# A change to a kernel

A Trainium2 kernel in raw Bass. Each change is traced through the code before it is run; then its result is given, and at the end why.

## The inputs

From the reference program:

~~~python
D_MODEL = 1024
BATCH = 1
SEQ = 512
DEPTH = 1
D_FF = 2816
A_WIDTH = 512
A_GROUPS = 8
A_GROUP_DIM = A_WIDTH // A_GROUPS
CHUNK = 128
B_HEADS = 8
B_QK_DIM = 64
B_V_DIM = 2 * B_QK_DIM
B_WIDTH = B_HEADS * B_V_DIM
ROPE_THETA = 500000.0
ROT_DIM = B_QK_DIM // 4
Q_BLOCK = 128
NORM_EPS = 1e-6
LN_EPS = 1e-5
COL_SIZES = (D_MODEL, D_MODEL, 2 * A_WIDTH,
             B_HEADS * 2 * B_QK_DIM, B_HEADS * 2 * B_QK_DIM, B_WIDTH)
IN_COLS = sum(COL_SIZES)
COL_SPLITS = tuple(int(c) for c in np.cumsum(COL_SIZES)[:-1])
_first_inputs = first_inputs
_narrow_inputs = first_inputs
D_SSM = 512
SSM_GROUP = 16
N_SSM_GROUPS = D_SSM // SSM_GROUP
SSM_STATE = 64
D_ATTN = D_MODEL - D_SSM
HEAD_DIM = 64
N_Q_HEADS = D_ATTN // HEAD_DIM
N_KV_HEADS = 2
Q_PER_KV = N_Q_HEADS // N_KV_HEADS
KV_DIM = N_KV_HEADS * HEAD_DIM
D_IN = D_SSM + D_ATTN + 2 * KV_DIM
WINDOW = 128
BLOCK = 128
N_BUCKETS = 32
MAX_DISTANCE = 128
CONV_WIDTH = 3
N_MOD = 6
EPS = 1e-6
NEG_INF = -1e30
def setup_inputs(seed=0):
    out = dict(first_inputs(seed))
    for name, value in second_inputs(seed + 1).items():
        if name != "x":
            out[name + "_2"] = value
    return out
def setup_inputs(seed=0):
    import zlib
    import numpy as np
    out = dict(_drawn_inputs(seed))
    spreads = {}
    factors = {'a_ln_gain': 4.415,
     'a_ln_bias': 4.485,
     'b_lambda_q1': 53.12,
     'norm1_w_2': 4.799,
     'lam_re_2': 64.0,
     'lam_im_2': 38.496,
     'log_dt_2': 45.56,
     'ssm_b_re_2': 48.976,
     'ssm_b_im_2': 52.64,
     'ssm_c_re_2': 53.52,
     'ssm_c_im_2': 51.296,
     'b_glu_2': 8.0,
     'q_norm_w_2': 8.0,
     'k_norm_w_2': 8.0,
     'sinks_2': 189.535,
     'out_norm_ssm_2': 6.604,
     'out_norm_attn_2': 6.439,
     'norm2_w_2': 4.353,
     'conv_b_2': 8.0}
    for name, (base, spread) in spreads.items():
        noise = np.random.default_rng([zlib.crc32(name.encode()), seed]).standard_normal(out[name].shape)
        drawn = base * np.exp(spread * noise) if base else spread * noise
        out[name] = jnp.asarray(drawn.astype(out[name].dtype))
    for name, factor in factors.items():
        out[name] = (out[name] * factor).astype(out[name].dtype)
    return out
~~~

## The kernel

This version passes the check below. Parts that the changes do not touch are left out, as marked.

~~~python
import itertools
import math
from contextlib import ExitStack
import numpy as np
import concourse.bass as bass
from concourse import mybir
F32 = mybir.dt.float32
F32R = mybir.dt.float32r
BF16 = mybir.dt.bfloat16
I32 = mybir.dt.int32
ALU = mybir.AluOpType
ACT = mybir.ActivationFunctionType
AX = mybir.AxisListType
P = 128
T = 512
# ... lines 16 to 28 left out
NS = 16
SG = 16
# ... lines 31 to 44 left out
CHUNK = 8
NC = T // CHUNK
NPOW = CHUNK + 1
QUAD = NS // 4
# ... lines 49 to 89 left out
        self.engine, self.semaphore, self.n = engine, semaphore, 0
# ... lines 91 to 94 left out
def build(nc, inp, rel_onehot, out):
    def col_major(w):
        return w.rearrange("l (k p) n -> p (l k) n", p=P)
    rot_dram = nc.dram_tensor("rotations", (P, 2, NS * NC), F32).ap()
    wb_dram = nc.dram_tensor("chunk_inputs", (P, NS, 2, 2, P // 2), F32).ap()
    ca_dram = nc.dram_tensor("chunk_outputs", (P, NS, 2, P), F32).ap()
    kernels_dram = nc.dram_tensor("chunk_kernels_in_rows", (P, NS, 2, P), F32).ap()
    tz_dram = nc.dram_tensor("chunk_kernels", (SG, NS, 2, CHUNK * SHIFT), F32).ap()
    band_dram = nc.dram_tensor("band", (NQ, P, BAND), F32)
    with ExitStack() as ctx:
# ... lines 105 to 107 left out
        def S(name):
            if name not in sems:
                sems[name] = ctx.enter_context(nc.semaphore(name))
            return sems[name]
# ... lines 112 to 158 left out
        h_hi, h_lo, tz, ca_out = overlay(
            2 * KD,
            (0, "h_hi", [P, KD, T], F32R), (KD, "h_lo", [P, KD, T], F32R),
            (0, "tz", [P, NS, 2, P], F32), (KD, "ca_out", [P, NS, 2, P], F32),
        )
        sb("h_area", [P, 2 * KD * T])
        (hid_hi, hid_lo, x_in, rows, oh, rel, gain_row, band, zero, bb, rot_ti, cc, powers, b_in, powers_back, c_in, angles8, wb_out,
         ca, wb_in, g_out, sines8, mod_acc, mod_raw) = overlay(
            2 * KF,
            (0, "hid_hi", [P, KF, T], F32R), (KF, "hid_lo", [P, KF, T], F32R),
            (0, "x_in", [P, TB, D], F32), (8, "rows", [P, 3, P], F32), (9, "oh", [33, BAND], F32),
            (10, "rel", [33, NQ], F32), (11, "gain_row", [2 * KD, P], F32), (BESIDE + 3, "band_row", [NQ, BAND], F32),
            (BESIDE, "zero", [P, ZEROS], F32),
            (BESIDE, "bb", [P, 2, NS, SG], F32), (BESIDE, "rot_ti", [P, NPOW + NC], I32), (BESIDE + 1, "cc", [P, 2, NS, SG], F32),
            (BESIDE + 2, "powers", [P, T], F32), (BESIDE + 3, "b_in", [P, 2, NS, SG], F32), (BESIDE + 3, "powers_back", [P, T], F32),
            (BESIDE + 4, "c_in", [P, 2, 4, 2, QK], F32), (BESIDE + 4, "angles8", [P, 2, NS // 2, NC], F32),
            (BESIDE + 4, "wb_out", [P, 2, 2, 2, P], F32),
            (KF + BESIDE, "ca", [P, 2, 2, 2, NPOW * SG], F32), (KF + BESIDE + 3, "wb_in", [P, 2, 2, 2, P], F32),
            (KF + BESIDE + 5, "g_out", [P, 2, P], F32), (14, "sines8", [P, 2, NS // 2, NC], F32),
# ... lines 178 to 192 left out
        (u2t, scan_t, ys, q2T, k2T, v2, wb, gate, uc, oc, rotc, yat, bias, q_sq, k_sq, pT, prob,
         z_hi, z_lo, yat_sq, ys_sq) = overlay(
            2 * KF,
            (0, "u2t", [P, NS, 2, TB, SG], F32), (12, "scan_t", [P, 4, NS // 2, NC], F32), (16, "ys", [P, 4, T], F32),
            (4, "q2T", [P, 4, T], F32), (8, "k2T", [P, NKV, T], F32), (10, "v2", [P, TB, NKV, QK], F32),
            (12, "wb", [P, NS, 2, 2, P // 2], F32), (12, "gate", [P, 4, T], F32),
            (20, "uc", [P, NS, 2, NC], F32), (20, "oc", [P, 4, T], F32), (24, "rotc", [P, 2, NS, NC], F32),
# ... lines 200 to 206 left out
        rot_t = powers[:, 3 * NS * NPOW:3 * NS * NPOW + NPOW + NC]
# ... lines 208 to 212 left out
        def u2_bank(b):
            return B[(4, 5, 6, 4)[b]]
        def u_bank(q):
            return B[(5, 6, 5, 5)[q]]
        def input_bank(half, part):
            return B[((6, 4), (5, 6))[half][part]]
        def chunk_bank(q):
            return B[(4, 7, 4, 5)[q]]
# ... lines 221 to 237 left out
        HALF = [slice(c * T // 2, (c + 1) * T // 2) for c in range(2)]
# ... lines 239 to 285 left out
        MIX2_PARTS = (("q2", 0, 2, 4), ("kv2", 2, 1, 4), ("u2", 3, 2, 4), ("glu", 5, 1, 4), ("w_out2", 6, 4, 8))
        PART = {name: (MIX + first, panels, outs) for name, first, panels, outs in MIX_PARTS}
# ... lines 288 to 319 left out
        def load_row(eng, name):
# ... lines 321 to 325 left out
            elif source.shape[1] != P:
                for c in range(4):
                    eng.dma_start(rows[at + 4 * c:at + 4 * c + 4, tile, :].rearrange("j (t p) -> j t p", t=2),
                                  source[8 * c:8 * c + 8].rearrange("(t j) p -> j t p", t=2)).then_inc(S("rows_landed"), 16)
                return
            eng.dma_start(rows[at:at + n, tile, :], source).then_inc(S("rows_landed"), 16)
        block = ctx.enter_context(nc.Block())
        @block.sync
        def _(sp):
            def load(n, source, k, c):
                if isinstance(n, int):
                    if n >= 2:
                        sp.wait_ge(S("w_split"), n - 1)
                else:
                    sp.wait_ge(S("w_split"), n[0] - 1)
                i = n if isinstance(n, int) else n[1]
                sp.dma_start(panel(w_raw, i, k, c), source).then_inc(S(f"w_landed{i % 2}"), 16)
            def load_parameters():
                for name in ROWS:
                    if name not in EARLY_ROWS:
                        load_row(sp, name)
                sp.dma_start(rel[0:32, :], inp["rel_bias_2"]).then_inc(S("rel_landed"), 16)
                sp.dma_start(oh[:], rel_onehot).then_inc(S("rel_landed"), 16)
            def load_spread():
                for tile, names in ((gains, ("b_q_norm", "b_k_norm", "q_norm_w_2", "k_norm_w_2")),
                                    (lam_in, ("b_lambda_q1", "b_lambda_k1", "b_lambda_q2", "b_lambda_k2"))):
                    for i, name in enumerate(names):
                        sp.dma_start(tile[:, i, :], inp[name][0].partition_broadcast(P)).then_inc(S("spread_landed"), 16)
                sp.dma_start(sink[:], inp["sinks_2"][0].partition_broadcast(P)).then_inc(S("spread_landed"), 16)
                sp.dma_start(log_dt[:], inp["log_dt_2"][0].partition_broadcast(P)).then_inc(S("spread_landed"), 16)
                for half in range(2):
                    sp.dma_start(s5[64 * half:64 * half + SG, 21:23, :].rearrange("h two n -> h (two n)"),
                                 inp["ssm_d_2"].rearrange("o (g h) -> h (o g)", h=SG), allow_slow_non_contiguous=True).then_inc(S("spread_landed"), 16)
                sp.dma_start(pos_i[:], inp["positions"].rearrange("o (b p) -> p (o b)", p=P),
                             allow_slow_non_contiguous=True).then_inc(S("spread_landed"), 16)
            def load_ffn(name, gate, up, gate_col, up_col, down):
# ... lines 362 to 364 left out
                if base == 0:
                    first_panel = panel(w_raw, 0, KD, PC)
                    sp.dma_start(first_panel[:, 0:KD // 2], gate_v[:, 0:KD // 2, 0:PC]).then_inc(S("w0_tables_landed"), 16)
                    sp.dma_start(first_panel[:, KD // 2:], gate_v[:, KD // 2:, 0:PC]).then_inc(S("w_landed0"), 16)
# ... lines 369 to 375 left out
                with sp.Fori(first, GU_STEPS) as i:
# ... lines 377 to 379 left out
                with sp.Fori(0, 2) as j:
# ... lines 381 to 387 left out
                    load(base + half, w[:, 4 * half:4 * half + 4, at:at + T], 4, T)
            def load_features(name, w, at, first=0, end=None):
                base, panels, _ = PART[name]
                for i in range(first, end or panels):
                    load(base + i, w[:, :, at + i * PC:at + (i + 1) * PC], KD, PC)
            x_v = inp["x"].rearrange("o (b p) d -> p (o b) d", p=P)
            for q in range(D // PC):
                sp.dma_start(x_in[:, :, q * PC:(q + 1) * PC], x_v[:, :, q * PC:(q + 1) * PC]).then_inc(S(f"x_landed{q}"), 16)
            load_ffn("ffn1", inp["ffn1_w_gate"], inp["ffn1_w_up"], 0, 0, inp["ffn1_w_down"])
            w_in = col_major(inp["w_in"])
            load_tokens("v_gm", w_in, W_IN_COL["v_gm"])
            load_features("u_gm", w_in, 2 * D)
            for name in ("qk0", "qk1", "qk2", "v0", "qk3", "v1"):
                load_tokens(name, w_in, W_IN_COL[name])
            load_features("g_a", w_in, 0)
            for i in range(2):
                load(PART["a_proj"][0] + i, col_major(inp["a_w_proj"])[:, :, i * T:(i + 1) * T], 4, T)
            load_features("g_b", w_in, D)
            load_features("b_proj", col_major(inp["b_w_proj"]), 0)
            load_features("w_out", col_major(inp["w_out"]), 0)
            load_ffn("ffn2", inp["ffn2_w_gate"], inp["ffn2_w_up"], 0, 0, inp["ffn2_w_down"])
# ... lines 409 to 422 stand in the diff
            out_v = out.rearrange("o (b p) d -> p (o b) d", p=P)
            for b in range(TB):
                for half in range(2):
                    sp.wait_ge(S(f"out_turned{half}"), b + 1)
                sp.dma_start(out_v[:, b, :], x_in[:, b, :]).then_inc(S("out_stored"), 16)
            sp.wait_ge(S("out_stored"), 16 * TB)
        @block.gpsimd
        def _(pool):
            done = Steps(pool, S("pool_done"))
            done(pool.memset(ones[:], 1.0))
            done(pool.memset(ident[:], 0.0))
            done(pool.memset(causal[:], 0.0))
            done(pool.affine_select(out=ident[:], in_=ident[:], compare_op=ALU.not_equal, fill=1.0, base=0,
                                    pattern=[[-1, P]], channel_multiplier=1))
            done(pool.affine_select(out=causal[:], in_=causal[:], compare_op=ALU.is_ge, fill=NEG, base=0,
                                    pattern=[[-1, P]], channel_multiplier=1))
            pool.memset(rel[32:33, :], 1.0).then_inc(S("consts_made"), 1)
            pool.wait_ge(S("consts_made"), 1)
            for i, source in enumerate((ident, causal)):
                pool.tensor_copy(mask_parts[:, i, :], source[:]).then_inc(S("consts_made"), 1)
            wm = col_major(inp["w_mod_2"])
# ... lines 444 to 502 left out
            def s5_times():
                done(pool.iota(rot_ti[:, 0:NPOW], pattern=[[1, NPOW]], base=0, channel_multiplier=0))
                done(pool.iota(rot_ti[:, NPOW:], pattern=[[CHUNK, NC]], base=0, channel_multiplier=0))
# ... lines 506 to 516 left out
            for t in range(2):
                for a in range(CHUNK):
                    late, b = divmod(a, TB)
                    at = 64 * t + SG * b
                    pool.dma_start(kernels_dram[at:at + SG, :, late, :], tz_dram[:, :, t, 2 * P * a:2 * P * a + P]).then_inc(S("kernels_stored"), 16)
# ... lines 522 to 527 left out
        def _(act):
            done = Steps(act, S("act_done"))
            def split(n, i=None):
                if i is None:
                    if n >= END:
                        return
                    i = n
                    act.wait_ge(S(f"w_landed{i % 2}"), 16 * (n // 2 + 1))
                    if n >= 2:
                        act.wait_ge(S("pe_done"), used(n - 2))
                else:
                    act.wait_ge(S(f"w_landed{i % 2}"), (n - (i % 2)) * 8 + 16)
                    act.wait_ge(S("pe_done"), (n - 2) * 4 + 4)
                act.copy(w_hi[i % 2][:], w_raw[i % 2][:]).then_inc(S("w_hi_done"), 1)
# ... lines 542 to 553 left out
            def norm_cast(name, hi=h_hi, shift=None, ks=None):
                for k in range(NORM_PARTS[name][0]) if ks is None else ks:
                    act.wait_ge(S("norm_h"), NORM_H[name] + k + 1)
                    source = tmp[:, 2 + k % 4, :]
                    if shift is None:
                        act.copy(hi[:, k, :], source).then_inc(S("norm_hi"), 1)
                    else:
                        act.activation(hi[:, k, :], source, ACT.Identity, bias=shift(k)).then_inc(S("norm_hi"), 1)
            def half_square(before, k, halves):
                wait_x(act, before, k, halves[-1])
                at = slice(HALF[halves[0]].start, HALF[halves[-1]].stop)
# ... lines 565 to 589 left out
            def stored(i, r):
# ... lines 591 to 593 left out
                act.copy(wb_out[:, r], B[(4, 7)[r]][:].rearrange("p (s w c) -> p s w c", s=2, w=2)).then_inc(S("wb_turned"), 1)
                act.wait_ge(S("wb_turned"), pair(i, r) + 1)
                for half in range(2):
                    for t in range(2):
                        act.dma_start(wb_dram[64 * t:64 * t + 64, 2 * pair(i, r):2 * pair(i, r) + 2, :, half, :],
                                      wb_out[64 * half:64 * half + 64, r, :, :, 64 * t:64 * t + 64]).then_inc(S(f"pair_stored{r}"), 16)
                act.wait_ge(S("g_read"), 8 * pair(i, r) + 8)
                for half in range(2):
                    for s in range(2):
                        own = slice(64 * half + 32 * s, 64 * half + 32 * s + SG)
                        rows_v = tz_dram[:, 2 * pair(i, r) + s, half, :]
                        act.dma_start(rows_v.rearrange("h (a c) -> h a c", a=CHUNK)[:, :, 0:P],
                                      g_out[own, r].unsqueeze(1).to_broadcast([SG, CHUNK, P])).then_inc(S(f"pair_stored{r}"), 16)
            def swiglu(name):
                base = BASE[name]
                for start, stop, _, extra in PHASES[name]:
# ... lines 610 to 620 left out
                    with act.Fori(start, stop) as i:
# ... lines 622 to 626 left out
                        for t in range(2):
                            act.wait_ge(S("hid"), i * 2 + (HID[name] + t + 3))
                            act.copy(hid_hi[:, bass.ds(i * 2 + t, 1), :], tmp[:, 2 + t:3 + t, :]).then_inc(S("hid_hi"), 1)
# ... lines 630 to 634 left out
                    if extra == 3:
                        act.wait_ge(S("angles_made"), 4)
                        for a in range(CHUNK):
                            ins = act.copy(pw_back[:, :, :, a], pw[:, :, :, CHUNK - 1 - a])
# ... lines 639 to 653 left out
            act.wait_ge(S("w0_tables_landed"), 16)
            act.copy(w_hi[0][:, 0:PANEL // 2], w_raw[0][:, 0:PANEL // 2]).then_inc(S("w0_begun"), 1)
            act.wait_ge(S("w_landed0"), 16)
            act.copy(w_hi[0][:, PANEL // 2:], w_raw[0][:, PANEL // 2:]).then_inc(S("w_hi_done"), 1)
# ... lines 658 to 705 left out
            def turned(j):
                dst = (qT, kT)[j // 2]
                for f in range(4):
                    act.wait_ge(S("qk_t"), 4 * j + f + 1)
                    act.copy(dst[:, 4 * (j % 2) + f, :], B[4 + f][:]).then_inc(S("qk_t_out"), 1)
            def queries_keys(j):
# ... lines 712 to 715 left out
                if j == 2:
                    for f in range(4):
                        act.wait_ge(S("ya_h"), 2 * f + 2)
                        act.copy(ya_hi[:, f, :], tmp[:, 4 + f % 2, :]).then_inc(S("ya_hi_out"), 1)
# ... lines 720 to 733 left out
            for f in range(2):
                act.wait_ge(S("ws_t"), f + 1)
                act.copy(wsT[:, 4 * f:4 * f + 4, :], B[6 + f][:].rearrange("p (g t) -> p g t", g=4)).then_inc(S("ws_t_out"), 1)
# ... lines 737 to 766 left out
            def a_turned(u):
# ... lines 768 to 771 left out
                act.copy(aT[:, u % 2, :keys], B[6][:, :keys]).then_inc(S("at_t_out"), 1)
            def o_out(u):
                h, i = UNITS[u]
                act.wait_ge(S("at_pv"), u + 1)
                done(act.copy(o_of(h)[:, i, :], B[7][:, 0:P]))
# ... lines 777 to 795 left out
            for h in range(HEADS):
                act.wait_ge(S("yb_h"), h + 1)
                act.copy(yb_hi[:, h, :], tmp[:, h % 4, :]).then_inc(S("yb_hi_out"), 1)
# ... lines 799 to 807 left out
            def m_hi_out(t):
                act.wait_ge(S("m_h"), t + 1)
                act.copy(m_hi[:, t, :], tmp[:, t % 4, :]).then_inc(S("m_hi_out"), 1)
# ... lines 811 to 832 left out
            for b in range(TB):
                act.wait_ge(S("pe_done"), used(n + 1, b + 1))
                act.copy(q2_raw[:, b, :], B[b][:]).then_inc(S("q2_out"), 1)
                act.activation(q_sq[:, b, :], B[b][:], ACT.Square).then_inc(S("q2_out"), 1)
            act.wait_ge(S("qk2_ssq"), 1)
            act.activation(stat[:, 0:32], stat[:, 0:32], ACT.Sqrt, scale=1.0 / QK, bias=eps_col).then_inc(S("qk2_root"), 1)
            split(n + 3)
            for b in range(TB):
                act.wait_ge(S("pe_done"), used(n + 2, b + 1))
                act.copy(k2_raw[:, b, :], B[b][:, 0:NKV * QK]).then_inc(S("kv2_out"), 1)
                act.copy(v2[:, b], B[b][:, NKV * QK:2 * NKV * QK].rearrange("p (n d) -> p n d", n=NKV)).then_inc(S("kv2_out"), 1)
            act.wait_ge(S("kv2_out"), 2 * TB)
            act.activation(k_sq[:], k2_raw[:], ACT.Square).then_inc(S("k2_sq"), 1)
            split(n + 4)
            act.wait_ge(S("qk2_ssq"), 2)
            act.activation(stat[:, 32:40], stat[:, 32:40], ACT.Sqrt, scale=1.0 / QK, bias=eps_col).then_inc(S("qk2_root"), 1)
            for f in range(6):
                act.wait_ge(S("qk2_t"), f + 1)
                if f < 4:
                    act.copy(q2T[:, f, :], B[f][:]).then_inc(S("qk2_t_out"), 1)
                else:
                    act.copy(k2T[:, f - 4, :], B[f - 2][:]).then_inc(S("qk2_t_out"), 1)
# ... lines 855 to 863 stand in the diff
            def chunk_out(q):
                act.wait_ge(S("o_made"), q + 1)
                act.copy(oc[:, q, :].rearrange("p (a j h) -> p j a h", a=CHUNK, j=4),
                         chunk_bank(q)[:].rearrange("p (j a h) -> p j a h", j=4, a=CHUNK)).then_inc(S("o_out"), 1)
            def sw_exp(u):
                b, n = SW_UNITS[u]
                lo = P if b == 0 else 0
                act.wait_ge(S("sw_max"), u + 1)
                for h in range(4):
                    p = prob[:, u % 2, h, lo:]
                    act.activation(p, p, ACT.Exp, bias=sw_cols(48, u)[:, h:h + 1], accum_out=sw_cols(56, u)[:, h:h + 1]).then_inc(S("sw_exp"), 1)
                act.activation(sw_cols(64, u), sw_cols(64, u), ACT.Exp).then_inc(S("sw_exp"), 1)
            def sw_scaled(u):
                act.wait_ge(S("sw_p"), u + 1)
                for h in range(4):
                    p = prob[:, u % 2, h, :]
                    act.activation(p, p, ACT.Identity, scale=sw_cols(80, u)[:, h:h + 1]).then_inc(S("sw_exp"), 1)
            def sw_turned(u):
                if u >= 2:
                    act.wait_ge(S("sw_pv"), u - 1)
                for i, kb in enumerate(SW_BLOCKS[u]):
                    act.wait_ge(S("sw_t"), SW_BEFORE[u] + i + 1)
                    act.copy(pT[:, u % 2, kb, :], B[2 * (u % 2) + kb][:]).then_inc(S("sw_t_out"), 1)
            def sw_out(u):
                b, n = SW_UNITS[u]
                act.wait_ge(S("sw_pv"), u + 1)
                act.copy(yat[:, 2 * n:2 * n + 2, b * P:(b + 1) * P], B[7][:, 0:2 * P].rearrange("p (j q) -> p j q", j=2)).then_inc(S("sw_out"), 1)
            def s5_gelu(tiles):
# ... lines 892 to 895 left out
                for t in tiles:
                    act.wait_ge(S("z_out"), t + 1)
                    act.copy(z_hi[:, t, :], ys[:, t, :]).then_inc(S("z_hi_out"), 1)
            def gates(tiles):
                for t in tiles:
                    act.wait_ge(S("pe_done"), used(PART["glu"][0], t + 1))
# ... lines 902 to 918 left out
            split(PART["glu"][0])
# ... lines 920 to 927 left out
            split(PART["glu"][0] + 1)
# ... lines 929 to 956 left out
            split(PART["glu"][0] + 2)
# ... lines 958 to 973 left out
            for part in range(2):
                at = slice(part * PANEL // 2, (part + 1) * PANEL // 2)
                ins = act.copy(w_hi[n % 2][:, at], w_raw[n % 2][:, at])
# ... lines 977 to 981 left out
            with act.Fori(0, GU_STEPS) as i:
# ... lines 983 to 993 left out
                for t in range(2):
                    act.wait_ge(S("hid"), i * 2 + (HID["ffn3"] + t + 3))
                    act.copy(hid_hi[:, bass.ds(i * 2 + t, 1), :], tmp[:, 4 + t:5 + t, :]).then_inc(S("hid_hi"), 1)
            down("ffn3")
            for b in range(TB):
                act.wait_ge(S("out_t"), 2 * b + 2)
                act.copy(x_in[:, b, T:D], B[(2 * b + 1) % 4][:]).then_inc(S("out_turned1"), 1)
        @block.vector
        def _(dve):
            done = Steps(dve, S("dve_done"))
            def split(n, i=None):
                if i is None:
                    if n >= END:
                        return
                    i = n
                dve.wait_ge(S("w_hi_done"), n + 1)
                if not isinstance(n, int) or n:
                    dve.wait_ge(S("w_split"), n)
                s = i % 2
                dve.tensor_tensor(w_lo[s][:], w_raw[s][:], w_hi[s][:].bitcast(F32), ALU.subtract).then_inc(S("w_split"), 1)
# ... lines 1014 to 1081 left out
            def s5_matrices():
# ... lines 1083 to 1091 left out
                for part in range(2):
                    dve.wait_ge(S("c_t"), part + 1)
                    for half in range(2):
                        own = slice(64 * half, 64 * half + 64)
                        c_v = B[4 + part][own].rearrange("p (c n) -> p c n", c=4)[:, :, 64 * half:64 * half + 64]
                        done(dve.tensor_copy(cc[own, part].rearrange("p (c j) h -> p c (j h)", c=4), c_v))
# ... lines 1098 to 1105 left out
            def s5_powers():
# ... lines 1107 to 1112 left out
                for half, s in itertools.product(range(2), range(2)):
                    own, dst = slice(64 * half, 64 * half + SG), slice(64 * half + 32 * s, 64 * half + 32 * s + SG)
                    factors = s5[own, 21:23, :].rearrange("p two n -> p (two n)").rearrange("p (k t j) -> p k t j", k=4, t=2)[:, :, half]
                    shape = [SG, 4, 4, SG]
                    done(dve.tensor_tensor(skip[dst].rearrange("p (k j) h -> p k j h", k=4), ident[own, own].unsqueeze(1).unsqueeze(1).to_broadcast(shape),
# ... lines 1118 to 1127 left out
            def prepared(i, r):
# ... lines 1129 to 1133 left out
                own = slice(2 * pair(i, r), 2 * pair(i, r) + 2)
                for n, d, table, source, dst in ((0, NPOW, pw, cc, ca), (6, CHUNK, pw_back, bb, wb_in)):
                    shape = [P, 2, d, SG]
                    a = [table[:, part, own, :].unsqueeze(3).to_broadcast(shape) for part in range(2)]
                    b = [source[:, part, own, :].unsqueeze(2).to_broadcast(shape) for part in range(2)]
# ... lines 1139 to 1156 left out
            def kernels_read(i):
                dve.wait_ge(S("pair_pe"), pair(i, 1) + 1)
                for r in range(2):
                    if i > MOD_END:
                        dve.wait_ge(S(f"pair_stored{r}"), 128 * (i - MOD_END))
                    for half in range(2):
                        for s in range(2):
                            own = slice(64 * half + 32 * s, 64 * half + 32 * s + SG)
                            g = B[5][own, P * r:P * r + P]
                            dve.tensor_tensor(g_out[own, r, 0:SG], g[:, 0:SG], skip[own, 2 * pair(i, r) + s, :], ALU.add).then_inc(S("g_read"), 1)
                            dve.tensor_copy(g_out[own, r, SG:], g[:, SG:]).then_inc(S("g_read"), 1)
# ... lines 1168 to 1179 left out
            def swiglu(name):
                base = BASE[name]
                setup = (s5_matrices, s5_first_angles, s5_second_angles, s5_powers)
                for start, stop, mods, extra in PHASES[name]:
# ... lines 1184 to 1192 left out
                    with dve.Fori(start, stop) as i:
# ... lines 1194 to 1196 left out
                        elif mods:
# ... lines 1198 to 1237 left out
            def down(name, factor, beside=()):
                base = BASE[name] + 2 * GU_STEPS
                for c in range(DOWN_PANELS):
# ... lines 1241 to 1250 left out
                    elif c % 4 == 3:
# ... lines 1252 to 1326 left out
            def s5_step():
                done(dve.tensor_scalar(lr, cols("lam_re_2"), -1e-4, None, ALU.min))
                for half in range(2):
                    own = slice(64 * half, 64 * half + 64)
                    done(dve.tensor_copy(s5[own, 15, :].rearrange("p (k j) -> p k j", k=4),
                                         log_dt[own].rearrange("p (k t j) -> p k t j", k=4, t=2)[:, :, half]))
# ... lines 1333 to 1562 left out
            p1(0)
            p1(1)
            p1_lo(0)
            half_x2(1, (6, ))
            p1_lo(1)
            half_x2(1, (7, ))
            wait_x(dve, "ffn2", KD - 1)
            p1(2)
            p1(3)
            p1_lo(2)
            p1_lo(3)
            half_root("p1", 1)
            for s in range(4, 2 * KD + 1):
                if s < 2 * KD:
                    p1(s)
                if s > 4:
                    p1_lo(s - 1)
                if s == 12:
                    split(BASE["mix2"] + 1)
            def chunks(half, between=()):
                re, im = (input_bank(half, part)[:].rearrange("p (s c) -> p s c", c=NC) for part in range(2))
# ... lines 1584 to 1592 stand in the diff
                dve.wait_ge(S("scan_in"), 4 * half + 2)
                done(dve.tensor_tensor(t[0], t[0], t[1], ALU.add))
                dve.wait_ge(S("scan_in"), 4 * half + 4)
                done(dve.tensor_tensor(t[2], t[2], t[3], ALU.subtract))
                for u in between:
                    sw_inverse(u)
                for s in range(NS // 2):
                    decay = s5[:, 20, NS // 2 * half + s:NS // 2 * half + s + 1].to_broadcast([P, NC])
                    for i in range(2):
                        dve.tensor_tensor_scan(t[2 * i + 1][:, s], decay, t[2 * i][:, s], 0.0, ALU.mult, ALU.add).then_inc(S("scanned"), 1)
                dve.wait_ge(S("scanned"), NS * (half + 1))
                for part, (first, second, op) in enumerate(((cosine, sine, ALU.subtract), (sine, cosine, ALU.add))):
                    done(dve.tensor_tensor(t[0], t[1], first, ALU.mult))
                    done(dve.tensor_tensor(t[2], t[3], second, ALU.mult))
                    ins = dve.tensor_tensor(state[:, part, own, 1:NC], t[0][:, :, 0:NC - 1], t[2][:, :, 0:NC - 1], op)
                    ins.then_inc(S("scan_out"), 1)
                    dve.wait_ge(S("scan_out"), 2 * half + part + 1)
            n = PART["q2"][0]
            split(n + 2)
            q_v = q2_raw[:].rearrange("p b (h d) -> p (b h) d", d=QK)
            k_v = k2_raw[:].rearrange("p b (h d) -> p (b h) d", d=QK)
# ... lines 1614 to 1657 left out
            def sw_scale(u):
                lo = P if SW_UNITS[u][0] == 0 else 0
                p = prob[:, u % 2, :, lo:]
                sw_inverse(u)
                dve.tensor_tensor(p, p, sw_cols(80, u).unsqueeze(2).to_broadcast([P, 4, 2 * P - lo]), ALU.mult).then_inc(S("sw_p"), 1)
            def z_split(tiles):
                for t in tiles:
                    dve.wait_ge(S("z_hi_out"), t + 1)
                    dve.tensor_tensor(z_lo[:, t, :], ys[:, t, :], z_hi[:, t, :].bitcast(F32), ALU.subtract).then_inc(S("z_split"), 1)
            def sw_last():
                dve.wait_ge(S("sw_t_out"), SW_BEFORE[7])
                dve.wait_ge(S("sw_pv"), 6)
                for kb in SW_BLOCKS[7]:
                    dve.wait_ge(S("sw_t"), SW_BEFORE[7] + kb + 1)
                    dve.tensor_copy(pT[:, 1, kb, :], B[2 + kb][:]).then_inc(S("sw_t_out"), 1)
                for u in (6, 7):
                    b, n = SW_UNITS[u]
                    z_split((u - 4, ))
                    dve.wait_ge(S("sw_pv"), u + 1)
                    dve.tensor_copy(yat[:, 2 * n:2 * n + 2, b * P:(b + 1) * P], B[7][:, 0:2 * P].rearrange("p (j q) -> p j q", j=2)).then_inc(S("sw_out"), 1)
            for u in (0, 2):
                sw_max(u)
                sw_max(u + 1)
                sw_scale(u)
# ... lines 1682 to 1697 stand in the diff
                dve.wait_ge(S("glu_gate"), t + 1)
                dve.tensor_tensor(ys[:, t, :], ys[:, t, :], gate[:, t, :], ALU.mult).then_inc(S("glu_out"), 1)
            norm("pa", yat, lambda k: col("out_norm_attn_2", k), hi=h_hi[:, 4:8], lo=h_lo[:, 4:8], width=T,
                 between={k + 2: lambda k=k: gated(k) for k in range(3)})
            gated(3)
            split(PART["glu"][0] + 2)
            norm("ps", ys, lambda k: col("out_norm_ssm_2", k), hi=h_hi[:, 0:4], lo=h_lo[:, 0:4], width=T)
            n, panels, _ = PART["w_out2"]
            for i in range(panels):
                for t in range(2 * i, min(2 * i + 2, KD - 1)):
                    dve.wait_ge(S("pe_done"), used(n + i, 2 * (t % 2) + 2))
                    dve.scalar_tensor_tensor(x[:, t, :], out2_bank(t)[:], mod[:, 16 + t:17 + t], x[:, t, :],
                                             ALU.mult, ALU.add).then_inc(S("mix2_x"), 1)
                if i < panels - 1:
                    split(n + i + 2)
            def half_x7(c):
                dve.wait_ge(S("pe_done"), used(n + 3, 3 + c))
                dve.scalar_tensor_tensor(x[:, 7, HALF[c]], tile7_bank(c)[:, HALF[c]], mod[:, 23:24], x[:, 7, HALF[c]],
                                         ALU.mult, ALU.add).then_inc(S("mix2_x"), 1)
            p2 = lambda s: half_h("p2", lambda k: gain2[:, 1, k:k + 1], s)
# ... lines 1718 to 1760 left out
        def _(pe):
# ... lines 1762 to 1777 left out
            def token_terms(n, k, c, b, hi, lo, k0=0, own=block_of):
                wh, wl = panel(w_hi, n, k, c), panel(w_lo, n, k, c)
                for i in range(k):
                    yield own(hi[:, k0 + i], b), wh[:, i, :]
                    yield own(hi[:, k0 + i], b), wl[:, i, :]
                    yield own(lo[:, k0 + i], b), wh[:, i, :]
# ... lines 1784 to 1787 left out
            def norm(name, only=None):
# ... lines 1789 to 1792 left out
                for d in range(direct) if only is None else only:
# ... lines 1794 to 1796 left out
                    elif name == "ps":
# ... lines 1798 to 1823 left out
            def by_k(n, banks, hi, lo, wait=None, ks=range(KD), first=0, last=KD - 1, wait_hi=None):
                wh, wl = panel(w_hi, n, KD, PC), panel(w_lo, n, KD, PC)
                for k in ks:
                    if wait_hi:
                        wait_hi(k)
                    for part, terms in enumerate((((wh, hi), (wl, hi)), ((wh, lo),))):
                        if wait and part == (1 if wait_hi else 0):
                            wait(k)
                        for t, bank in enumerate(banks):
                            at = slice(t * P, (t + 1) * P)
# ... lines 1834 to 1887 left out
            def chunk_pair(i, r):
# ... lines 1889 to 1897 left out
                at = slice(P * r, P * r + P)
                for part in range(2):
                    for half in range(2):
                        own = slice(64 * half, 64 * half + 64)
                        for s in range(2):
                            dst = slice(64 * half + 32 * s, 64 * half + 32 * s + SG)
                            mm = pe.matmul(B[5][dst, at], bb[own, part, 2 * pair(i, r) + s, :], ca[own, r, part, s, 0:P],
# ... lines 1905 to 1952 left out
            def first_sums():
                pe.wait_ge(S("rows_landed"), 16 * (len(ROWS) + 6))
                pe.wait_ge(S("x_turned"), KD + 1)
                for tile in range(3):
                    n = ROW_COUNTS[tile]
                    pe.transpose(B[4][:, tile * P:tile * P + n], rows[0:n, tile, :], ident[0:n, 0:n]).then_inc(S("rows_t"), 1)
# ... lines 1959 to 1970 left out
            def tokens(name, before, first=None, own=block_of, between=None, inside=None, bank=lambda b: B[b]):
                n = PART[name][0]
                for half in range(2):
                    pe.wait_ge(S("w_split"), n + half + 1)
                    wh, wl = panel(w_hi, n + half, 4, T), panel(w_lo, n + half, 4, T)
                    if first and half == 0:
                        for k in range(4):
                            for wait, terms in ((ready_hi, ((h_hi, wh), (h_hi, wl))), (ready, ((h_lo, wh),))):
                                wait(first)(k)
                                for b in range(TB):
                                    for i, (h, w) in enumerate(terms):
                                        mm = pe.matmul(bank(b)[:], own(h[:, k], b), w[:, k, :], start=k == 0 and wait is ready_hi and i == 0,
# ... lines 1983 to 1987 left out
                    for b in range(TB):
# ... lines 1989 to 1992 left out
                        mm = stream(bank(b)[:], token_terms(n + half, 4, T, b, h_hi, h_lo, 4 * half, own), 12, half == 0, half == 1)
# ... lines 1994 to 1999 left out
            def features(name, evac, before, hi, lo, wait=None, start=0, bank=bank_of, end=None):
                n, panels, outs = PART[name]
                for t in range(start, end or outs):
# ... lines 2003 to 2007 left out
                    elif before:
# ... lines 2009 to 2012 left out
            def turn(j):
                pe.wait_ge(S("qk_done"), j + 1)
                for f in range(4):
                    if j:
                        pe.wait_ge(S("qk_t_out"), 4 * (j - 1) + f + 1)
                    elif f >= 2:
# ... lines 2019 to 2084 left out
            def scores(u):
# ... lines 2086 to 2095 left out
                for m in range(2):
                    half = slice(64 * m, 64 * m + 64)
# ... lines 2098 to 2178 left out
            def u2_products():
                first = PART["u2"][0]
                for b, half in ((0, 0), (1, 0), (2, 0), (0, 1), (1, 1), (2, 1), (3, 0), (3, 1)):
                    if b == 0:
                        pe.wait_ge(S("w_split"), first + half + 1)
                    if (b, half) == (3, 0):
                        pe.wait_ge(S("u2_out"), 2)
                    for j, (stationary, moving) in enumerate(token_terms(first + half, 4, T, b, h_hi, h_lo, 4 * half, chunk_steps)):
                        mm = pe.matmul(u2_bank(b)[:], stationary, moving, start=half == 0 and j == 0, stop=half == 1 and j == 11)
# ... lines 2188 to 2195 left out
                pe.wait_ge(S("kv2_out"), 2 * TB)
                pe.wait_ge(S("qk2_made"), 1)
                for f in range(4):
                    for b in range(TB):
                        mm = pe.transpose(B[f][:, b * P:(b + 1) * P], q2_raw[:, b, f * P:(f + 1) * P], ident[:])
                    mm.then_inc(S("qk2_t"), 1)
            def turned_keys():
                pe.wait_ge(S("qk2_made"), 2)
                for n in range(NKV):
                    pe.wait_ge(S("qk2_t_out"), n + 3)
                    for b in range(TB):
                        head = k2_raw[:, b, n * QK:(n + 1) * QK]
                        for twice in range(2):
                            mm = pe.matmul(B[2 + n][twice * QK:(twice + 1) * QK, b * P:(b + 1) * P], head, ident[:], start=True, stop=True)
                    mm.then_inc(S("qk2_t"), 1)
            def chunk_turn(q):
                pe.wait_ge(S("u2_out"), 2 * TB)
                if q >= 2:
                    pe.wait_ge(S("u_moved"), (1, 3)[q - 2])
                for j in range(4):
# ... lines 2216 to 2234 stand in the diff
                if u == 0:
                    pe.wait_ge(S("qk2_t_out"), 6)
                if u >= 2:
                    pe.wait_ge(S("sw_t_out"), SW_BEFORE[u - 1])
                for slot in range(2):
                    for odd in range(2):
                        half = slice(64 * odd, 64 * odd + 64)
                        mm = pe.matmul(B[2 * (u % 2) + odd][:, slot * 2 * P + lo:(slot + 1) * 2 * P], q2T[half, 2 * n + slot, b * P:(b + 1) * P],
                                       k2T[half, n, (b - 1) * P + lo:(b + 1) * P], start=True, stop=True)
                        if slot:
                            mm.then_inc(S("sw_s"), 1)
            def sw_turn(u):
                pe.wait_ge(S("sw_p"), u + 1)
                if u in (4, 5):
                    pe.wait_ge(S("sw_exp"), 30 + 4 * (u - 3))
                for kb in SW_BLOCKS[u]:
                    for h in range(4):
                        mm = pe.transpose(B[2 * (u % 2) + kb][:, h * P:(h + 1) * P], prob[:, u % 2, h, kb * P:(kb + 1) * P], ident[:])
                    mm.then_inc(S("sw_t"), 1)
            def sw_values(u):
                b, n = SW_UNITS[u]
                pe.wait_ge(S("sw_t_out"), SW_BEFORE[u + 1])
                if u:
                    pe.wait_ge(S("sw_out"), u)
                if u == 4:
                    pe.wait_ge(S("o_out"), 2)
                for kb in SW_BLOCKS[u]:
                    heads = pT[:, u % 2, kb, :].rearrange("p (j two q) -> p two j q", j=2, two=2)
                    for half in range(2):
# ... lines 2264 to 2286 stand in the diff
                for j in range(4):
                    for part in range(2):
                        for t in range(2):
                            own = slice(64 * t, 64 * t + 64)
                            mm = pe.matmul(chunk_bank(q)[own, j * P:(j + 1) * P], state[own, part, QUAD * q + j, :], ca_out[own, QUAD * q + j, part, :],
                                           start=False, stop=j == 3 and part == 1)
                mm.then_inc(S("o_made"), 1)
            def turn_back(q):
                pe.wait_ge(S("o_out"), q + 1)
                if q == 0:
                    pe.wait_ge(S("scan_in"), 8)
                elif q == 1:
                    pe.wait_ge(S("z_out"), 1)
                for a in range(CHUNK):
                    for t in range(2):
                        own = slice(64 * t, 64 * t + 64)
                        mm = pe.matmul(turned_bank(q)[own, a * NC:(a + 1) * NC],
                                       oc[own, q, a * NC:(a + 1) * NC], ident[own, own],
                                       start=True, stop=True)
                mm.then_inc(S("y_t"), 1)
            def glu(t, ks):
                n = PART["glu"][0]
                wh, wl = panel(w_hi, n, 4, T), panel(w_lo, n, 4, T)
                if ks[0] == 0:
# ... lines 2311 to 2313 left out
                    elif t == 1:
# ... lines 2315 to 2317 left out
                at = slice(t * P, (t + 1) * P)
# ... lines 2319 to 2330 left out
            sw_scores(0)
            sw_scores(1)
            project(26)
            sw_turn(0)
            project(6)
            sw_turn(1)
            sw_scores(2)
            sw_values(0)
            project(6)
            sw_scores(3)
            sw_values(1)
            project(16)
            sw_turn(2)
            chunk_turn(0)
            chunk_turn(1)
            sw_turn(3)
            sw_scores(4)
            sw_values(2)
            sw_scores(5)
            chunk_inputs(0)
# ... lines 2351 to 2370 stand in the diff
            glu(0, (0, 1))
            turn_back(2)
            sw_turn(6)
            turn_back(3)
            sw_turn(7)
            glu(1, (0, 1))
            sw_values(6)
            glu(2, (0, 1))
            sw_values(7)
            glu(0, (2, ))
            glu(1, (2, ))
            norm("pa")
            glu(2, (2, ))
            for t in range(3):
                glu(t, (3, ))
            glu(3, range(4))
            n = PART["w_out2"][0]
            def out2(i, name, ks):
                pe.wait_ge(S("w_split"), n + i + 1)
                by_k(n + i, [out2_bank(2 * i), out2_bank(2 * i + 1)], h_hi, h_lo,
                     lambda k: pe.wait_ge(S("norm_split"), NORM[name] + k % 4 + 1), ks, first=4, last=3)
# ... lines 2392 to 2486 left out
~~~

## The check

Each version is built for the chip and then run in the instruction-level simulator with its race detector on. The run must end, and the outputs must be finite and agree with the reference within bounds. A version can fail by a data race, a semaphore race, a deadlock, NaN or inf, wrong values, a read of memory that it has not written, or a refusal by the build. The simulator fills memory that was never written with NaN and refuses most reads of bytes that still belong to an earlier tile. The race detector takes semaphore waits and drains, with what follows from them, as order. Queue order serves between TensorE's matmuls and transposes, except in the row-tile case below; on another engine it does not order a compute instruction's write after an earlier compute instruction's read, whatever the distance. It also counts as data races, when nothing orders them, two engines on one PSUM bank and 32-partition quadrant, reads included; two matmuls from different row tiles of one tiling mode into one bank and quadrant; and two Pool instructions in which different Q7 cores both read or both write the same 16 partitions, the cores being counted from each operand's start partition. A wait on an engine's compute instruction covers its earlier compute instructions. Most reads of SBUF or PSUM bytes last written under another tensor's name are refused, padding included.

## Change 1, to the kernel above

~~~diff
--- before.py
+++ after.py
@@ -409,14 +409,22 @@
             w_in = col_major(inp["w_in_2"])
             load_tokens("q2", w_in, T)
             wait_x(sp, "ffn2", KD - 1)
-            sp.dma_start(wb[:], wb_dram[:]).then_inc(S("w0_tables_landed"), 16)
+            wb_to, wb_from = (tile[:].rearrange("p (w q s) i l c -> p w q (s i l c)", w=2, q=2) for tile in (wb, wb_dram))
+            sp.dma_start(wb_to[:, :, 0], wb_from[:, :, 0]).then_inc(S("w0_tables_landed"), 16)
+            for rows in range(2):
+                sp.dma_start(wb_to[64 * rows:64 * rows + 64, :, 1],
+                             wb_from[64 - 64 * rows:P - 64 * rows, :, 1]).then_inc(S("w0_tables_landed"), 16)
             sp.dma_start(rotc[:].rearrange("p w s c -> p w (s c)"), rot_dram[:]).then_inc(S("w0_tables_landed"), 16)
             load(PART["kv2"][0], w_in[:, :, 2 * T:2 * T + PC], KD, PC)
             load_tokens("u2", w_in, 0)
             load(PART["glu"][0], col_major(inp["w_glu_2"]), 4, T)
             sp.wait_ge(S("pe_done"), used(PART["u2"][0] + 1))
             sp.wait_ge(S("kernels_stored"), 32 * CHUNK)
-            sp.dma_start(tz[:], kernels_dram[:]).then_inc(S("tz_landed"), 16)
+            tz_to, tz_from = (tile[:].rearrange("p (w q s) l c -> p w q (s l c)", w=2, q=2) for tile in (tz, kernels_dram))
+            sp.dma_start(tz_to[:, :, 0], tz_from[:, :, 0]).then_inc(S("tz_landed"), 16)
+            for rows in range(2):
+                sp.dma_start(tz_to[64 * rows:64 * rows + 64, :, 1],
+                             tz_from[64 - 64 * rows:P - 64 * rows, :, 1]).then_inc(S("tz_landed"), 16)
             sp.dma_start(ca_out[:], ca_dram[:]).then_inc(S("ca_landed"), 16)
             load_features("w_out2", col_major(inp["w_out_2"]), 0)
             load_ffn("ffn3", inp["w_up_2"], inp["w_up_2"], 0, FF, inp["w_down_2"])
@@ -855,9 +863,9 @@
             def u2_moved(b):
                 first = PART["u2"][0]
                 act.wait_ge(S("pe_done"), used(first, b + 1) if b < 3 else used(first + 1))
-                for t in range(2):
-                    act.copy(u2t[:, :, t, b, :].rearrange("p (k j) h -> p k j h", k=4),
-                             u2_bank(b)[:].rearrange("p (k t j h) -> p t k j h", k=4, t=2, j=4)[:, t]).then_inc(S("u2_out"), 1)
+                for rows, blocks in ((0, slice(0, 4, 3)), (1, slice(1, 3))):
+                    act.copy(u2t[:, :, rows, b, :].rearrange("p (w q j) h -> p w q j h", w=2, q=2),
+                             u2_bank(b)[:].rearrange("p (w x j h) -> p w x j h", w=2, x=4, j=4)[:, :, blocks]).then_inc(S("u2_out"), 1)
             def u_moved(q):
                 act.wait_ge(S("u_t"), q + 1)
                 act.copy(uc[:, QUAD * q:QUAD * q + QUAD], u_bank(q)[:].rearrange("p (s c t) -> p s t c", s=QUAD, t=2)).then_inc(S("u_moved"), 1)
@@ -1584,9 +1592,9 @@
                 own = slice(NS // 2 * half, NS // 2 * half + NS // 2)
                 cosine, sine = rotc[:, 0, own], rotc[:, 1, own]
                 t = [scan_t[:, i] for i in range(4)]
-                dve.wait_ge(S("bu"), half + 1)
+                dve.wait_ge(S("bu"), 2 * half + 2)
                 if half == 0:
-                    dve.wait_ge(S("w0_tables_landed"), 48)
+                    dve.wait_ge(S("w0_tables_landed"), 80)
                     done(dve.memset(state[:, :, :, 0:1], 0.0))
                 for i, (a, w) in enumerate(((re, cosine), (im, sine), (im, cosine), (re, sine))):
                     dve.tensor_tensor(t[i], a, w, ALU.mult).then_inc(S("scan_in"), 1)
@@ -1682,16 +1690,16 @@
                 sw_scale(u + 1)
             sw_max(4)
             sw_max(5)
-            split(PART["glu"][0])
             chunks(0, (4, 5))
             chunks(1)
             sw_max(6)
             sw_max(7)
+            split(PART["glu"][0])
             z_split((0, 1))
+            sw_scale(6)
+            sw_scale(7)
             dve.wait_ge(S("sw_out"), 6)
             dve.tensor_tensor(yat_sq[:, :, 0:3 * P], yat[:, :, 0:3 * P], yat[:, :, 0:3 * P], ALU.mult).then_inc(S("yat_squared"), 1)
-            sw_scale(6)
-            sw_scale(7)
             sw_last()
             split(PART["glu"][0] + 1)
             def gated(t):
@@ -2216,19 +2224,22 @@
                     mm = pe.transpose(u_bank(q)[:, j * P:(j + 1) * P], u2t[:, QUAD * q + j].rearrange("p t b h -> p (t b h)"), ident[:])
                 mm.then_inc(S("u_t"), 1)
             def chunk_inputs(half):
-                pe.wait_ge(S("w0_tables_landed"), 48)
+                pe.wait_ge(S("w0_tables_landed"), 80)
                 pe.wait_ge(S("u_moved"), 2 + 2 * half)
                 if half:
                     pe.wait_ge(S("scan_in"), 4)
-                for s in range(NS // 2):
-                    st = NS // 2 * half + s
-                    for part in range(2):
+                for first_part in range(2):
+                    if first_part:
+                        pe.wait_ge(S("bu"), 2 * half + 1)
+                    for s in range(QUAD):
                         for late in range(2):
                             for t in range(2):
-                                own = slice(64 * t, 64 * t + 64)
-                                mm = pe.matmul(input_bank(half, part)[own, s * NC:(s + 1) * NC], wb[own, st, part, late, :],
-                                               uc[own, st, late, :], start=late == 0, stop=late == 1)
-                mm.then_inc(S("bu"), 1)
+                                own, other = slice(64 * t, 64 * t + 64), slice(64 - 64 * t, P - 64 * t)
+                                for j, part, rows in ((s, first_part, own), (QUAD + s, 1 - first_part, other)):
+                                    st = NS // 2 * half + j
+                                    mm = pe.matmul(input_bank(half, part)[rows, j * NC:(j + 1) * NC], wb[own, st, part, late, :],
+                                                   uc[own, st, late, :], start=late == 0, stop=late == 1)
+                    mm.then_inc(S("bu"), 1)
             def sw_scores(u):
                 b, n = SW_UNITS[u]
                 lo = P if b == 0 else 0
@@ -2264,23 +2275,22 @@
                         mm = pe.matmul(B[7][64 * half:64 * half + 64, 0:2 * P].rearrange("p (j q) -> p j q", j=2), v2[:, b - 1 + kb, n, :],
                                        heads[:, half], start=kb == SW_BLOCKS[u][0], stop=kb == SW_BLOCKS[u][-1])
                 mm.then_inc(S("sw_pv"), 1)
-            def within_chunks(q):
-                if q == 0:
-                    pe.wait_ge(S("tz_landed"), 16)
+            def within_chunks(half):
+                if half == 0:
+                    pe.wait_ge(S("tz_landed"), 48)
                     pe.wait_ge(S("scan_in"), 4)
-                elif q == 1:
                     pe.wait_ge(S("sw_out"), 4)
-                elif q == 2:
+                else:
                     pe.wait_ge(S("o_out"), 1)
-                else:
                     pe.wait_ge(S("scan_in"), 8)
                 for j in range(4):
                     for late in range(2):
                         for t in range(2):
-                            own = slice(64 * t, 64 * t + 64)
+                            own, other = slice(64 * t, 64 * t + 64), slice(64 - 64 * t, P - 64 * t)
                             later = P // 2 * late
-                            pe.matmul(chunk_bank(q)[own, j * P + later:(j + 1) * P], uc[own, QUAD * q + j, late, :], tz[own, QUAD * q + j, late, later:],
-                                      start=j == 0 and late == 0, stop=False)
+                            for q, rows in ((2 * half, own), (2 * half + 1, other)):
+                                pe.matmul(chunk_bank(q)[rows, j * P + later:(j + 1) * P], uc[own, QUAD * q + j, late, :],
+                                          tz[own, QUAD * q + j, late, later:], start=j == 0 and late == 0, stop=False)
             def from_states(q):
                 pe.wait_ge(S("ca_landed"), 16)
                 pe.wait_ge(S("scan_out"), 2 * (q // 2) + 2)
@@ -2351,20 +2361,18 @@
             chunk_turn(2)
             sw_values(3)
             chunk_turn(3)
+            chunk_inputs(1)
             within_chunks(0)
-            chunk_inputs(1)
-            within_chunks(1)
             sw_turn(4)
             sw_turn(5)
             from_states(0)
             from_states(1)
             sw_scores(6)
             sw_scores(7)
-            within_chunks(2)
+            within_chunks(1)
             turn_back(0)
             sw_values(4)
             turn_back(1)
-            within_chunks(3)
             sw_values(5)
             from_states(2)
             from_states(3)
~~~

### Trace

1. The hunks in order.
 - sp: `wb` load split into three DMAs (48 on `w0_tables_landed`), and `tz` load split into three (48 on `tz_landed`); quads q=1 of each half arrive with partition halves swapped.
 - act `u2_moved`: the two copies now choose blocks (0,3) and (1,2) of u2_bank.
 - dve `chunks`: `bu` target 2·half+2, tables target 80.
 - dve: `split(glu)` moves after `sw_max(7)`; `sw_scale(6)`/`(7)` move ahead of the `yat_sq` multiply.
 - pe `chunk_inputs`: two passes by `first_part`, row tile and column tile decoupled, `bu` incremented twice.
 - pe `within_chunks(half)`: two quads at once into two banks.
 - pe order: `chunk_inputs(1)` before `within_chunks(0)`, and the later pieces merged.

2. Semaphore counts. Before: `w0_tables_landed` had first panel 16, wb 16, rotc 16 = 48. After: 16 + 3·16 + 16 = 80, and both printed readers wait for 80. The early act wait for 16 comes before any of the new DMAs: they stand behind `wait_x(sp, "ffn2", KD - 1)`. `tz_landed` is 48 and its sole printed reader waits 48. `bu`: half 0 gives 1 and 2, half 1 gives 3 and 4; dve waits 2 and 4. pe waits for `bu` ≥ 2·half+1 between passes, and the waits are exact.

3. DMA shapes. `wb` is [P, NS, 2, 2, 64]; "p (w q s) i l c -> p w q (s i l c)" with w=2, q=2 gives s=4, so run 4·2·2·64=1024 floats, contiguous. `wb_to[:, :, 0]` is [P,2,1024]. For rows=0, destination 0:64 takes source 64:128; for rows=1, 64:128 takes 0:64. Index quads: s index = 8w+4q+s, so q=1 is slots 4-7 and 12-15. All bytes of `wb` are written. `wb_dram` is an `.ap()`, so `[:]` and rearrange hold. `tz` is [P,16,2,128]: run 4·2·128=1024, likewise whole. Loop name `rows` in sp: does it shadow the tile `rows`? Assigning `rows` in the function `_(sp)` makes it local to that function. `load_row` is defined outside `_` and uses the closed-over `rows` of `build`, so it keeps the tile. Within sp's printed body `rows[...]` is not used, and `load_parameters` calls `load_row`. That closes for sp. In act, `rows` is local to `u2_moved`; in pe, `rows` inside `chunk_inputs` and `within_chunks` is local to them, while `first_sums` reads the outer one.

4. `u2_moved`. u2_bank columns are 512 = (w 2, x 4, j 4, h 16). Old: (k 4, t 2, j 4, h 16): group k·8 + t·4 + j; t is the upper or lower row half. x = 2·(k mod 2) + t with w = k div 2, k = 2w+q. Old t=0 takes x=0,2; t=1 takes x=1,3. New rows=0 takes x = 0,3 (slice(0,4,3)), so q=0→t=0 and q=1→t=1; rows=1 takes x=1,2, so q=0→t=1, q=1→t=0. Thus for q=1 quads the halves are swapped in `u2t`, hence in `uc`. This matches the swapped `wb` and `tz`. The output view "p (w q j) h" with w=2,q=2 gives [p,2,2,4,16]; input [p,2,2,4,16] after the block slice. Dims are p plus four free, with the output stepping over t and b: w, q and j share a stride in `u2t` (slot stride 2·TB·SG=128), so w,q,j merge, h separate. The input: w stride 256, x stride 192 or 64, j and h contiguous (64 merged). Is the operand too deep for the engine? Unmerged it is p,w,q,j,h, five with the partition; the old form p,k,j,h was four. The ISA layout is a 4-D tensor of `step_elem`/`num_elem` pairs besides the channel count, by the Trainium skill's SBUF page. The `prob`-style copies here use fewer, but `stored` uses p s w c, and `chunk_inputs`' neighbours show 4 dims. With the merges above the output has two free dims and the input at most three, which fits that layout.

5. The swapped layout through the chunk turn. `chunk_turn` transposes u2t[s] as (t b h) into partitions: t·64 + b·16 + h. `uc[own, st, ...]` rows 64t hold block t; for q=1 quads, rows 0-63 hold half 1. `uc` rearrange "p (s c t) -> p s t c" is unchanged.

6. `chunk_inputs`. For j=s (quad 0): own rows → output own rows, part=first_part. For j=QUAD+s: operand rows own hold data of the other half, output to `other`. Correct pairing: `wb[own]` after the swap holds the source of the other half, and `uc[own]` likewise, output rows `other`. Values agree. Bank pairs: input_bank(0)=B6 (part 0), B4 (part 1). In pass 0: quad 0 to B6, quad 1 to B4. Row tile 0 (t=0): B6 rows 0-63 and B4 rows 64-127. Row tile 64 (t=1): B6 rows 64-127 and B4 rows 0-63. In a bank and quadrant only one row tile writes per pass. Between passes bank B6 rows 64-127 take row tile 0 (quad 1, part 0) where row tile 64 wrote; the `bu` wait orders them by completion. Before the pass, the PSUM skill's rule on row tiles is met.

7. Accumulation bits. Each (j, part, rows) group has late=0 start then late=1, columns disjoint per j. With start per j clearing the whole bank × quadrants' bits: between a group's late 0 and late 1, does another start land in the same bank and quadrants? Order at s: late 0, t 0, both j; late 0, t 1, both; then late 1. At (B6, rows 0-63) only t=0, j=s: one start then its stop. (B6, rows 64-127): t=1, j=s. B4 rows 64-127: t=0; rows 0-63: t=1. One open group each. Closed.

8. Cross-half hazards. chunk_inputs(1) uses B5 (part 0) and B6 (part 1). B6 was read by chunks(0): waits `scan_in` ≥ 4 — the four multiplies. B5: u_bank(0)=B5, u_bank(2)=B5, u_bank(3)=B5; u_moved ≥ 4 covers reads. The prior writers of B5 by transposes are full-row (128), and they completed before act's copies. Chunk_inputs(0) on B4 and B6: B4 was u2_bank(3), read under `u2_out`; B6 was u_bank(1), read under u_moved ≥ 2. Chunk_turn(2),(3) wait on u_moved 1 and 3, into B5. Closed.

9. `within_chunks(0)`: q=0 → B4, q=1 → B7. B4 read by chunks(0), closed by `scan_in` ≥ 4. B7 from sw_values, `sw_out` ≥ 4 covers units 0-3; sw_values(3) precedes. Row tiles: B4 rows 0-63 from t=0; B7 rows 64-127 from t=0; B7 rows 0-63 from t=1. One row tile per bank×quadrant. But earlier B4 writes in pass 1 came from row tile 64 in some rows: ended before `bu`, hence before the dve reads and `scan_in`. For B7 the earlier sw_values are K=128. Start is only j=0, late=0, columns 0:128 written; later j lands on cleared bits. late=1 with j=0 columns 64:128 accumulates. Correct.

10. `from_states` then writes the same banks: `chunk_bank(q)[own, ...]` from `state[own]`, row tile 64t, rows 64t. For q=0 that agrees with step 9's tiles. For q=1 (B7): rows 0-63 now receive row tile 0, after `within_chunks(0)` wrote those rows from row tile 64. Is a completion wait between them? Printed in `from_states`: `ca_landed`, `scan_out` ≥ 2·(q//2)+2, then one elided area (lines up to 2286 are shown in the diff, so its body is complete). `within_chunks` increments nothing: its matmuls have no `then_inc`. Does anything transitive cover it? A wait covers earlier compute instructions of an engine through any later increment on one of its compute instructions: `sw_turn(4)` and `sw_turn(5)` follow `within_chunks(0)` and increment `sw_t`. from_states(0) follows, increments `o_made`, and act's `chunk_out(0)` waits it; but does pe wait for a consequence before from_states(1)? `ca_landed` is a DMA issued long before. `scan_out` ≥ 2 comes from chunks(0) on dve, which needs `bu` 2 and `sw_inverse(4)`/(5) with `sw_exp`; act's sw_exp needs `sw_max`, not sw_turn. sw_turn(4) waits `sw_p` ≥ 5 and `sw_exp` ≥ 34, neither produced from a pe step after within_chunks(0).

11. So for q=1, nothing but pe queue order stands between row tile 64 → B7 rows 0-63 and row tile 0 → B7 rows 0-63. Do the intervening full-row transposes serve as order? sw_turn(4),(5) use all 128 rows into B0-B3, and MATMULs, the TensorE page says, start and complete in program order; yet the check excepts row tiles from queue order. from_states(0) also lies between. 

12. Step 11 needs a correction. Queue order is lost only between different row tiles. Each transpose of `sw_turn(4)` and `sw_turn(5)` spans 128 rows, so it shares rows with row tile 64 before it and row tile 0 after it. That gives the chain `within_chunks(0)` → `sw_turn` → `from_states(1)`, with order at each link. For q=3 (B5), `sw_values(4)` and `sw_values(5)` contract over 128 rows and stand between `within_chunks(1)` and `from_states(3)`. Only the two passes of `chunk_inputs` have nothing of full height between, and there the `bu` wait stands. Whether the detector credits this chain is the residual doubt.

13. `within_chunks(1)`: B4 by `o_out` ≥ 1, B5 by `scan_in` ≥ 8. `turned_bank` is left out; the old code wrote B5 after `turn_back(0)` with only `scan_in` 8, and now writes it before. `uc` and `oc` share area 20: each quad is 512 floats in both, and `chunk_out(q)` writes quad q only after `o_made`, which follows all reads of quad q. Quads 2 and 3 stay intact.

14. Deadlock and dve moves. `bu` 4 comes earlier than before; `within_chunks(0)` needs `sw_out` 4, already wanted by the old `within_chunks(1)` in almost the same place. `split(glu)` still precedes `split(glu+1)`, and `tz` is issued without waiting for it. `sw_scale(6)` and `(7)` now run before the `sw_out` 6 wait, and each needs its own max and exp.

15. Forecast: values agree through the double swap, counts agree, banks are guarded. The riskiest new access is `from_states(1)` into B7 rows 0-63 after row tile 64; the full-height transposes of `sw_turn(4)` and `(5)` order it. A pass is expected, with a data race as the alternative.

Verdict before the run: it passes the check (chance of passing: 66 in 100).

### Result

The version failed with a data race.

~~~text
PsumBankConflict: PSUM bank conflict (core 0): PE WRITE(bank7) and the earlier PE WRITE(bank7) both use PSUM bank 7, partitions 0-31, and nothing orders them: the earlier instruction is PE instruction #6035 and engine PE is only synchronized with PE instructions through #5971. PSUM collision: two Tensor Engine matmuls from different row tiles (stationary operands at SBUF partitions 64 and 0, tiling mode 64x64) write the same PSUM bank quadrant (partitions 0-63 and 0-63) without ordering. The PE array runs different row tiles of one tiling mode concurrently; on trn2 this is NRT error 1004 (PSUM_COLLISION) at 4 or more fp32 columns per matmul and silently wrong sums at 1-2 columns.
Prior Instruction I-11654 :  PE Matmult out=[dt.float32@bank7_set+448:[[512, 64], [1, 64]]] in=[dt.float32@tz_set+264128:[[4096, 64], [1, 64]], dt.float32@uc_set+132032:[[2048, 64], [1, 64]]] start_tensor_calc=False stop_tensor_calc=False tile_size=(64, 64) tile_position=(64, 0) 
Current Instruction I-11695 :  PE Matmult wait:S[scan_out]>=2 out=[dt.float32@bank7_set:[[512, 64], [1, 128]]] in=[dt.float32@ca_out_set+1024:[[4096, 64], [1, 128]], dt.float32@tmp_set+256:[[3072, 64], [1, 64]]] start_tensor_calc=False stop_tensor_calc=False tile_size=(64, 64) tile_position=(0, 0) 
~~~

## Trying a fix

Steps 10 and 11 found it. The prior write is `within_chunks(0)` at row tile 64, the current one `from_states(1)` at row tile 0, both on bank 7. Step 12's chain is no order. Quad 3 in B5 has the same slip; odd quads need completion waits.

~~~diff
--- before.py
+++ after.py
@@ -2293,4 +2293,8 @@
                                           tz[own, QUAD * q + j, late, later:], start=j == 0 and late == 0, stop=False)
             def from_states(q):
+                if q == 1:
+                    pe.wait_ge(S("sw_t"), SW_BEFORE[6])
+                elif q == 3:
+                    pe.wait_ge(S("sw_pv"), 6)
                 pe.wait_ge(S("ca_landed"), 16)
                 pe.wait_ge(S("scan_out"), 2 * (q // 2) + 2)
~~~

`sw_turn(5)` brings `sw_t` to `SW_BEFORE[6]` behind `within_chunks(0)`, and `sw_values(5)` brings `sw_pv` to 6 behind `within_chunks(1)`. Waiting for them therefore covers the swapped-row writes to B7 and B5. All counted increments are queued before their waits, so neither wait closes a cycle. Quads 0 and 2 keep their row tiles. The remaining risk is a later fault, for instance in the left-out `turned_bank`; a pass is likelier. Chance of passing: 86 in 100.

The patched version passed the check.

The pass, not run on a chip, confirms that waits in `from_states` close the fault. The `sw_t` wait cures quad 1 and keeps the change, but it also makes `from_states(1)` wait for `sw_turn(5)`, which the fault does not ask for. By the printed uses of `SW_BEFORE`, whose definition is left out, `SW_BEFORE[5]` is the count after `sw_turn(4)` and would do; it was not run. "Quad 3 in B5 has the same slip" is false: `sw_values(5)` already waits for `sw_out` 5, which needs `sw_pv` 5 from `sw_values(4)`, after `within_chunks(1)`. That branch, untested alone, only adds order.

## Why change 1 failed

Before the change, both functions sent row tile t to rows 64t, so one row tile wrote each quadrant and queue order sufficed. The check and the Trainium skill's PSUM page forbid unordered writes from different row tiles of one tiling mode into one bank and quadrant; the page reports an error or wrong sums on trn2, so the hazard is real. Whether this pair would overlap on a chip, with `sw_turn(4)` and `sw_turn(5)` between, is not run.

The trace in hindsight. Steps 10 and 11 found the exact pair and the missing wait. Step 12 then dropped it: "Each transpose of `sw_turn(4)` and `sw_turn(5)` spans 128 rows", hence an ordering chain. No stated rule gives that. The check withholds queue order across row tiles and names semaphore waits and drains as order; a full-height transpose is neither. Step 15 repeated the assumption.

The change itself pointed the other way: `chunk_inputs` received `pe.wait_ge(S("bu"), 2 * half + 1)` between its swapped passes, while no matching wait was put between the swapped `within_chunks` and `from_states`. Step 12 noticed that wait but explained it by the absence of a full-height matmul.

Step 12 was right that `within_chunks(1)` and `from_states(3)` are ordered in B5, but for a false reason: the semaphore wait in `sw_values(5)` orders them, not the 128-row matmuls.

Step 10's phrase about an elided area in `from_states` is also muddled: its body is printed whole.

To carry over. When a change decouples the operand's partition half from the output's half in tiled matmuls, list each bank quadrant's earlier and later writers by row tile, and require a drain or a semaphore wait, direct or through another engine, wherever the row tile changes within one tiling mode; matmuls of full height in between do not count as order for the check.
